# A change to a kernel

A Trainium2 kernel in raw Bass. Each change is traced through the code before it is run; then its result is given, and at the end why.

## The inputs

From the reference program:

~~~python
D_MODEL = 1024
BATCH = 1
SEQ = 512
DEPTH = 2
GRID_W = 64
CTX_LEN = 256
D_MIX = D_MODEL
GROUP_W = D_MIX // 4
HEAD_DIM = 64
NA_HEADS = GROUP_W // HEAD_DIM
NA_WIN_ROWS = 8
NA_WIN_COLS = 16
CONV_CH = GROUP_W
CONV_K = 31
GQA_Q_HEADS = GROUP_W // HEAD_DIM
GQA_KV_HEADS = GQA_Q_HEADS // 2
DIFF_HEADS = 4
DIFF_QK_DIM = GROUP_W // (2 * DIFF_HEADS)
DIFF_V_DIM = 2 * DIFF_QK_DIM
N_EXPERTS = 16
D_EXPERT = D_MODEL
EC_CAPACITY_FACTOR = 2
Q_BLOCK = 128
ROPE_BASE = 10000.0
EPS = 1e-6
IN_SPLITS = (
    NA_HEADS * HEAD_DIM, NA_HEADS * HEAD_DIM, NA_HEADS * HEAD_DIM,
    2 * CONV_CH,
    GQA_Q_HEADS * HEAD_DIM, GQA_KV_HEADS * HEAD_DIM, GQA_KV_HEADS * HEAD_DIM,
    2 * DIFF_HEADS * DIFF_QK_DIM, 2 * DIFF_HEADS * DIFF_QK_DIM, DIFF_HEADS * DIFF_V_DIM,
)
D_IN = sum(IN_SPLITS)
IN_OFFSETS = tuple(int(v) for v in np.cumsum(IN_SPLITS)[:-1])
kernel_name = "hybrid_parallel_group_diffusion_block"
~~~

The reference program's inputs, by name, type and shape:

~~~text
x: float32 [1, 512, 1024]
c: float32 [1, 1024]
ctx: float32 [1, 256, 1024]
c_ctx: float32 [1024]
norm1_g: float32 [2, 1024]
w_mod: float32 [2, 1024, 6144]
b_mod: float32 [2, 6144]
w_in: float32 [2, 1024, 2560]
na_rpb: float32 [2, 4, 15, 31]
conv_dw_w: float32 [2, 31, 256]
conv_dw_b: float32 [2, 256]
conv_ln_g: float32 [2, 256]
conv_ln_b: float32 [2, 256]
conv_pw_w: float32 [2, 256, 256]
conv_pw_b: float32 [2, 256]
gqa_qn_g: float32 [2, 64]
gqa_kn_g: float32 [2, 64]
diff_lq1: float32 [2, 32]
diff_lk1: float32 [2, 32]
diff_lq2: float32 [2, 32]
diff_lk2: float32 [2, 32]
diff_norm_g: float32 [2, 64]
w_out: float32 [2, 1024, 1024]
norm2_g: float32 [2, 1024]
w_router: float32 [2, 1024, 16]
w_gate: float32 [2, 16, 1024, 1024]
w_up: float32 [2, 16, 1024, 1024]
w_down: float32 [2, 16, 1024, 1024]
final_g: float32 [1024]
~~~

## The kernel

This version passes the check below. Parts that the changes do not touch are left out, as marked.

~~~python
from contextlib import ExitStack
import math
import numpy as np
import concourse.bass as bass
from concourse import mybir
F32 = mybir.dt.float32
I32 = mybir.dt.int32
U32 = mybir.dt.uint32
ALU = mybir.AluOpType
ACT = mybir.ActivationFunctionType
AX = mybir.AxisListType
P = 128
D = 1024
KD = D // P
LAT, CTX = 512, 256
TOK = LAT + CTX
TL, TC = LAT // P, CTX // P
# ... lines 18 to 32 left out
PAIRS = E // 2
# ... lines 34 to 49 left out
for _name, _n in (("ident", P), ("ones_d", P), ("ones_c", P), ("ones_h", P), ("swap32", P), ("swap16", P),
                  ("mask", MASK_N), ("eps", 1), ("pick", 4)):
# ... lines 52 to 67 left out
N_EX, N_PT = 8, 2
PT_AT = WORK_AT
EX_AT = PT_AT + N_PT * 2 * TOK
# ... lines 71 to 92 left out
def program(nc, a, out):
    ctx = ExitStack()
    with ctx:
        def sb(name, shape):
            return ctx.enter_context(nc.sbuf_tensor(name, shape, F32))
# ... lines 98 to 112 left out
        rsum = sb("rsum", [P, 16])
        rows_l = ctx.enter_context(nc.sbuf_tensor("rows_l", [P, PAIRS], I32))
        rows_c = ctx.enter_context(nc.sbuf_tensor("rows_c", [64, PAIRS], I32))
        add_l = ctx.enter_context(nc.sbuf_tensor("add_l", [64, E], I32))
# ... lines 117 to 122 stand in the diff
        def view(at, *shape, parts=P):
            n = int(np.prod(shape))
            v = arena[0:parts, at:at + n]
            if len(shape) == 2:
# ... lines 127 to 130 left out
        def sm(l, name):
            lo, hi = SMALL[name]
            return small[:, l, lo:hi]
        def cst(name, parts=P):
# ... lines 135 to 140 stand in the diff
        val = view(V_AT, 6, 640)
        acc, th, z = view(ACC_AT, 2, ACCW), view(TH_AT, 2, TOK), view(Z_AT, 2, ZW)
        a_raw = arena[:, ACC_AT:ACC_AT + 2 * TOK].rearrange("p (a b) -> p a b", b=TOK)
        tab = view(TAB_AT, 4, LAT)
# ... lines 145 to 148 left out
        ex = view(EX_AT, N_EX, TOK)
# ... lines 150 to 156 left out
        rk = view(RK_AT, 4, P, parts=TK)
        wrk, top = view(WRK_AT, LAT, parts=TK), view(VAL_AT, 64, parts=TK)
# ... lines 159 to 162 left out
        s_ctx, yc = view(XC_AT, CTX), view(EX_AT + 3 * TOK, D)
        y_two = u[:, :, :].rearrange("p k t -> p (k t)")[:, 4 * D:6 * D].rearrange("p (e d) -> p e d", d=D)
        yrl, yrc = y_two[0:64, :, :], y_two[64:96, :, :]
        y_back = u[:, :, :].rearrange("p k t -> p (k t)").rearrange("p (t d) -> p t d", d=D)
# ... lines 167 to 171 left out
        rank_t = view(SLOT_AT + 64, 64, parts=E).bitcast(U32)
        HE_L = (HE_AT, NINTH_AT + KD * BLK)
        he_of = [[view(HE_L[l] + i * KD * 64, KD, 64) for i in range(3 - l)] for l in range(LAYERS)]
        h_tok_of = [[view(at_ + i * 512, 512) for i in range(3 - l)] for l, at_ in enumerate((HTOK_AT, YL_AT))]
        xe_of = [[view(XE_AT + i * KD * 192, KD, 192) for i in range(2)], [view(HE_L[1] + 2 * KD * 64, KD, P)] * 2]
        assert HE_L[1] + 2 * KD * 64 + KD * P <= YL_AT
# ... lines 178 to 189 stand in the diff
                SINCE[n] = n_
                sig[n, 0] = sig[n, 1] = ctx.enter_context(nc.semaphore(n))
        def since(n, l):
            return l * SINCE[n]
        per_layer = "tap e_clear u_st e_s e_g e_xmm e_xev e_gu e_tanh e_h e_dn e_y e_sc e_acc self".split()
        for n in ("e_ht", "e_hev", "e_cgu"):
            sig[n] = ctx.enter_context(nc.semaphore(n))
        at_sem = {n: ctx.enter_context(nc.semaphore("at_" + n))
                  for n in "s_mm s_max s_exp s_rec p_norm t_mm t_act t_dve o_mm o_ev self s_half".split()}
# ... lines 199 to 201 left out
        def parts_of(l, second=False):
            both = [(0, LAT, 0), (LAT, CTX, 1)]
            return both[:1] if (l and second) else both
# ... lines 205 to 208 left out
        STREAM += [("bias", 0)] + [("mod", m) for m in range(8, 13)]
        STREAM += [("out", 0, 0), ("out", 0, 1)] + [("mod", m) for m in range(13, 2 * MOD_BLOCKS)]
        STREAMS = [STREAM, [("in", 1, b) for b in range(IN_BLOCKS)] + [("bias", 1)] + [("out", 1, b) for b in range(OUT_BLOCKS)]]
# ... lines 212 to 238 left out
        def values(i):
            return [("v", i, t) for t in range(TL + TC)]
# ... lines 241 to 245 left out
        P_STEPS += [("blk", 3), ("t", 10), ("c_mean",)] + values(1)[:3] + [("c_sq",)] + values(1)[3:5] + [("c_var",)]
# ... lines 247 to 285 left out
        for l in range(LAYERS):
            at_l = Attention()
            at_l.base = dict(totals)
            tiles = [("lat", t) for t in range(TL)] + [("ctx", t) for t in range(TC if l == 0 else 0)]
# ... lines 290 to 336 left out
        def _(sp):
# ... lines 338 to 349 left out
            for l in range(LAYERS):
                for key in STREAMS[l]:
# ... lines 352 to 355 left out
                    elif key[0] == "bias":
# ... lines 357 to 361 left out
                for j in range(12 * PAIRS):
# ... lines 363 to 369 left out
                    elif j < 9 and s == 6:
                        sp.wait_ge(sig["u_st", l], 16 * (TL + (TC if l == 0 else 0)))
                    elif j < 9 and s == 7:
                        sp.wait_ge(sig["ut_ev", l], since("ut_ev", l) + 2 * (TL + (TC if l == 0 else 0)))
                    fill(at["exp", l] + j, a["w_exp"][l, j // 12, j % 12])
            for k in range(KD):
                sp.wait_ge(sig["fin_out"], k + 1)
# ... lines 377 to 379 left out
        def _(pe):
# ... lines 381 to 409 left out
            def mod_pick(m, bank, tok, c0=256):
                pe.wait_ge(sig["mod_cp"], m + 1)
                for x in range(2):
                    mm = pe.matmul(ps[:, bank, c0 + 4 * x:c0 + 4 + 4 * x], tok[:, P * x:P * x + P], cst("pick"),
                                   start=True, stop=True)
                mm.then_inc(sig["mod_pk"], 1)
            def modulation(ms):
                for m in ms:
                    mod_products(m, mod_bank(m))
                    if m > ms[0]:
# ... lines 420 to 444 stand in the diff
                for step in P_STEPS:
                    what = step[0]
                    if what == "blk":
# ... lines 448 to 451 left out
                        if blk == 0:
                            pe.wait_ge(sig["n1_root", l], since("n1_root", l) + 1)
                    elif what == "t":
                        kind, _, ct, _ = T_TILES[step[1]]
                        if nt >= 2:
                            pe.wait_ge(sig["t_ev", l], since("t_ev", l) + nt - 1)
                        b = 2 * (nt % 2)
                        halves = [(0, LAT, b)] + ([(LAT, CTX, b + 1)] if t_width(l, kind) > LAT else [])
# ... lines 460 to 464 left out
                        nt += 1
                        pay()
                        now = (at["in", l, blk], sig["t_mm", l], since("t_mm", l) + nt)
                    elif what == "v":
                        _, c0, cn, _ = V_COLS[step[1]]
                        t = step[2]
                        if nv == 2 * (TL + TC):
# ... lines 472 to 474 left out
                        for k in range(KD):
                            if nv == 0:
                                pe.wait_ge(sig["n1_u", l], since("n1_u", l) + k + 1)
                            elif nv == TL:
# ... lines 479 to 489 left out
                    elif what == "c_mean":
                        pe.wait_ge(sig["tap", l], 2 * TAPS)
                        for j in range(2):
                            for t0, n, c in pc:
                                s0 = t0 + (2 * HALO if c else 0)
                                mm = pe.matmul(ps[:, 6 + c, 0:n], cst("ones_c"), acc[:, j, s0:s0 + n],
                                               start=j == 0, stop=j == 1)
                        mm.then_inc(sig["c_mean", l], 1)
                    elif what == "c_var":
                        pe.wait_ge(sig["c_sq", l], since("c_sq", l) + 2)
                        for j in range(2):
                            for t0, n, c in pc:
                                mm = pe.matmul(ps[:, 6 + c, 0:n], cst("ones_c"), tmp[j][:, t0:t0 + n],
                                               start=j == 0, stop=j == 1)
                        mm.then_inc(sig["c_var", l], 1)
                    elif what == "c_pw":
                        co = step[1]
                        if co == 0:
                            pe.wait_ge(sig["c_act", l], since("c_act", l) + 1)
# ... lines 509 to 557 left out
                for _, what, i in sorted(steps):
# ... lines 559 to 580 left out
                    elif what == "turn":
# ... lines 582 to 592 left out
                        for x, y in enumerate(blocks_):
                            p, e = at_l.heads[h0 + y // n]
                            mm = pe.transpose(ps[:, 3 + i % 4, P * x:P * x + P],
                                              ex[:, (2 * p + e) % N_EX, P * (y % n):P * (y % n) + P], cst("ident"))
# ... lines 597 to 620 left out
                wp = parts_of(0)[:2 - l]
                if l == 0:
                    pe.wait_ge(sig["mod_ev"], MOD_N[0])
                for i in range(2):
                    pe.wait_ge(sig["dn_sq", l], since("dn_sq", l) + i + 1)
                    for t0, n, c in wp:
                        mm = pe.matmul(ps[:, 2 * i + c, 0:n], cst("ones_h"), ex[:, i, t0:t0 + n], start=True, stop=True)
                    mm.then_inc(sig["dn_mm", l], 1)
                pe.wait_ge(sig["c_y", l], since("c_y", l) + 1)
                def out_products(i, ks):
                    for k in ks:
                        for t0, n, c in wp:
# ... lines 633 to 635 left out
                for i in range(KD):
# ... lines 637 to 645 left out
                    mm = out_products(i, range(6 if i < 2 else 0, KD))
                    mm.then_inc(sig["o_mm", l], 1)
                    pay()
                    if ct == 3:
# ... lines 650 to 662 stand in the diff
                        mod_products(m, 4 + m % 2)
                    pay()
                    for m in MOD_N:
                        mod_pick(m, 4 + m % 2, MOD_TOK["out"][m % 2])
                nt = TL + (TC if l == 0 else 0)
                wr = small[:, l, SMALL["router"][0]:SMALL["b_mod"][1]]
                for gs in ((0, 1), (2,))[:nt // 2 - 1]:
# ... lines 670 to 677 left out
                for x in range(2):
                    mm = pe.transpose(ps[:, 3, P * x:P * x + 16 * nt], rt[0:16 * nt, P * x:P * x + P],
                                      cst("ident", 16 * nt)[:, 0:16 * nt])
                mm.then_inc(sig["r_mm", l], 1)
# ... lines 682 to 684 left out
                for x in range(2 * nt):
                    if x == UT_FIRST:
                        pe.wait_ge(sig["r_aff", l], since("r_aff", l) + 1)
                        for t in range(nt):
                            mm = pe.transpose(ps[0:E, t // 4, P * (t % 4):P * (t % 4) + P], lg[:, t, :], cst("ident"))
                        mm.then_inc(sig["r_tr", l], 1)
                    if x >= 2:
                        pe.wait_ge(sig["ut_ev", l], since("ut_ev", l) + x - 1)
                    for y in range(4):
                        mm = pe.transpose(ps[:, 4 + x % 2, P * y:P * y + P],
                                          u[:, 4 * (x % 2) + y, P * (x // 2):P * (x // 2) + P], cst("ident"))
# ... lines 696 to 707 left out
                for x in range(4 if both else 2):
                    mm = pe.transpose(ps[:, 3, tk * x:tk * x + tk], rk[0:tk, x, :], cst("ident", tk)[:, 0:tk])
                mm.then_inc(sig["r_ptr", l], 1)
                pe.wait_ge(sig["ut_ev", l], since("ut_ev", l) + 2 * nt)
# ... lines 712 to 720 left out
                def gather(buf, cnt, groups=range(4)):
                    pe.wait_ge(sig["e_g", l], (cnt + 1) * (32 if both else 16))
                    for g0 in groups[::2]:
                        pe.wait_ge(sig["e_xev", l], cnt * 4 + g0)
                        for y in range(4):
                            d0, bank, c0 = P * (2 * g0 + y), 6 + y // 2, XW * (y % 2)
                            mm = pe.transpose(ps[:, bank, c0:c0 + P], xt[:, d0:d0 + P], cst("ident"))
# ... lines 728 to 756 left out
                def y_fill(n):
                    if n == 0:
                        pe.wait_ge(sig["y_back"], 16 * (TL + TC))
# ... lines 760 to 849 left out
                if both:
                    pe.wait_ge(sig["e_s", l], 1)
                    pe.wait_ge(sig["e_y", l], DN * PAIRS + DN // 2)
                    for dt in range(KD):
                        if dt == KD // 2:
                            pe.wait_ge(sig["e_y", l], DN * (PAIRS + 1))
                        pe.wait_ge(sig["e_acc", l], FILLS - 1 + dt)
# ... lines 857 to 866 stand in the diff
            act.activation(cond_t[:], cond[:], ACT.Tanh, scale=0.5).then_inc(sig["cond_tanh"], 1)
            def mod_copy(m, bank, tok):
                act.wait_ge(sig["mod_mm"], m + 1)
# ... lines 870 to 875 stand in the diff
                        if k >= 3:
                            act.wait_ge(sig["n2_add", l], since("n2_add", l) + k - 2)
                        act.activation(ex[:, k % 2 if k else 3, 0:t1], h[:, k, 0:t1], ACT.Square).then_inc(sig["n2_sq", l], 1)
                        continue
                    if k >= 2:
                        act.wait_ge(sig["n1_mm", l], since("n1_mm", l) + k - 1)
                    if l:
                        act.wait_ge(sig["e_acc", l - 1], FILLS + k + 1)
                    act.activation(ex[:, k % 2, 0:t1], h[:, k, 0:t1], ACT.Square).then_inc(sig["n1_sq", l], 1)
                if which == "n2":
# ... lines 886 to 892 stand in the diff
                if which == "n2" and l == 0:
                    for m in MOD_N:
                        mod_copy(m, 4 + m % 2, MOD_TOK["out"][m % 2])
                sh = 0 if which == "n1" else 24
                for t0, n, c in parts:
                    for k in range(KD):
                        act.wait_ge(sig[which + "_pre", l], since(which + "_pre", l) + KD * c + k + 1)
                        act.activation(u[:, k, t0:t0 + n], u[:, k, t0:t0 + n], ACT.Identity,
                                       bias=mod[:, l, sh + k, c:c + 1]).then_inc(sig[which + "_u", l], 1)
            for l in range(LAYERS):
# ... lines 903 to 906 left out
                norm("n1", l, parts_of(l))
                act.wait_ge(sig["n1_u", l], since("n1_u", l) + 2 * KD)
                nt = nv = 0
                pc = parts_of(0)[:2 - l]
                wc = pc[-1][0] + pc[-1][1]
                for step in P_STEPS:
                    what = step[0]
                    if what == "t":
                        kind, _, _, dst = T_TILES[step[1]]
                        wd = t_width(l, kind)
                        src = bank2(2 * (nt % 2), wd)
                        act.wait_ge(sig["t_mm", l], since("t_mm", l) + nt + 1)
# ... lines 919 to 922 left out
                        else:
                            scale = {"nq": HD ** -0.5, "dq": DQ ** -0.5}.get(kind, 1.0)
                            last = act.activation(qk[:, dst, 0:wd], src, ACT.Copy, scale=scale)
                        last.then_inc(sig["t_ev", l], 1)
                        nt += 1
# ... lines 928 to 933 left out
                    elif what == "c_sq":
                        act.wait_ge(sig["c_cent", l], since("c_cent", l) + 1)
# ... lines 936 to 940 left out
                    elif what == "c_var":
                        act.wait_ge(sig["c_var", l], since("c_var", l) + 1)
                        act.activation(tmp[2][:, 0:wc], bank2(6, wc), ACT.Sqrt,
                                       bias=cst("eps")).then_inc(sig["c_root", l], 1)
# ... lines 945 to 951 left out
                    elif what == "c_pw":
                        co = step[1]
                        act.wait_ge(sig["c_pw", l], since("c_pw", l) + co + 1)
                        act.activation(conv_y[:, co, 0:wc], bank2(6, wc), ACT.Identity, scale=0.5,
                                       bias=sm(l, "pw_b")[:, co:co + 1]).then_inc(sig["c_out", l], 1)
# ... lines 957 to 960 left out
                    elif what == "hn":
# ... lines 962 to 964 left out
                        act.activation(hn_tmp[i][:, 0:wd], bank2(HN_BANK[i], wd), ACT.Sqrt,
                                       bias=cst("eps")).then_inc(sig["hn_root", l], 1)
# ... lines 967 to 978 left out
                for _, what, i in sorted(steps):
# ... lines 980 to 983 left out
                    elif what == "exp":
                        kn = keys(at_l.pairs[i // 2])
                        act.wait_ge(s["s_max"], s0["units"] + i + 1)
                        act.activation(ex[:, i % N_EX, 0:kn], ex[:, i % N_EX, 0:kn], ACT.Exp, scale=-1.0,
                                       bias=negmax[:, i % 16:i % 16 + 1],
# ... lines 989 to 1004 left out
                for i in range(2):
                    act.activation(ex[:, i, 0:wc], u[:, 6 + i, 0:wc], ACT.Square).then_inc(sig["dn_sq", l], 1)
                for i in range(2):
                    act.wait_ge(sig["dn_mm", l], since("dn_mm", l) + i + 1)
                    act.activation(ex[:, i, 0:wc], bank2(2 * i, wc), ACT.Sqrt, bias=cst("eps")).then_inc(sig["dn_root", l], 1)
                act.wait_ge(sig["dn_done", l], since("dn_done", l) + 2)
                norm("n2", l, parts_of(l, True))
                nt = TL + (TC if l == 0 else 0)
                act.wait_ge(sig["r_cp", l], since("r_cp", l) + 1)
                act.activation(lg[:, 0:nt, :], lg[:, 0:nt, :], ACT.Exp).then_inc(sig["r_exp", l], 1)
                for x in range(2 * nt):
                    if x == UT_FIRST:
                        act.wait_ge(sig["r_tr", l], since("r_tr", l) + 1)
# ... lines 1018 to 1043 left out
                act.wait_ge(sig["ut_ev", l], since("ut_ev", l) + 2 * nt)
# ... lines 1045 to 1047 left out
                for pp in range(PAIRS // 2):
                    for half_p in range(2):
# ... lines 1050 to 1062 left out
                        def take_y(dh, i):
                            act.wait_ge(sig["e_dn", l], pp * (2 * DN) + DN * half_p + (DN // 2) * dh + i + 1)
                            final = both and 2 * pp + half_p + 1 == PAIRS
                            if both and dh == 0 and i == 0 and not final:
                                act.wait_ge(sig["e_addl"], pp * 64 + 32 * half_p)
                            elif both and dh == 0 and i == 2 and not final:
                                act.wait_ge(sig["e_addc"], pp * 64 + 32 * half_p)
                            elif not both:
                                act.wait_ge(sig["e_sc", l], pp * 16 + 8 * half_p)
                            for c in range(2):
                                c0 = 512 * dh + 256 * c
                                if final and i == 2:
# ... lines 1075 to 1079 left out
                                if both and i < 2 and not final:
# ... lines 1081 to 1083 left out
                                if both and not final:
# ... lines 1085 to 1103 left out
                            take_gather(1 - half_p, pp * 2 + half_p + 1, range(2))
                        for i in range(1, NI):
                            take_y(0, i)
                        if more:
# ... lines 1108 to 1120 stand in the diff
            def link(ins, key):
                selfs[key] = selfs.get(key, 0) + 1
                ins.then_inc(sig[key], 1)
                dve.wait_ge(sig[key], selfs[key])
            dve.wait_ge(sig["loaded"], 48)
            for l in range(LAYERS):
                lv = sm(l, "lam").rearrange("p (a b) -> p a b", b=DQ)
                for i in range(2):
                    dve.tensor_tensor_reduce(ex[:, i, 0:DQ], lv[:, 2 * i, :], lv[:, 2 * i + 1, :], 1.0, 0.0, ALU.mult,
# ... lines 1130 to 1132 left out
            link(dve.scalar_tensor_tensor(cond[:], cond_t[:], 1.0, cond[:], ALU.add, ALU.mult), "self0")
            link(dve.tensor_scalar(cond[:], cond[:], 0.5, None, ALU.mult), "self0")
            dve.tensor_copy(cond_w[:, :, :].rearrange("p k (r c) -> p k r c", c=2),
                            cond[:].unsqueeze(2).to_broadcast([P, KD, 16, 2])).then_inc(sig["cond_done"], 1)
# ... lines 1137 to 1156 left out
            def make_gain(l, i):
                g = sm(l, ("norm1", "norm2")[i]).rearrange("p (k c) -> p k c", c=2)
                dve.scalar_tensor_tensor(gain[:, i, :, :], mod[:, l, 24 * i + 8:24 * i + 16, :], 1.0, g, ALU.add,
                                         ALU.mult).then_inc(sig["gain_done"], 1)
                dve.wait_ge(sig["gain_done"], 2 * l + i + 1)
            def invert(l, part):
                t0, n, c = part
# ... lines 1164 to 1176 stand in the diff
                    dve.wait_ge(sig["n1_root", 0], 1)
                    for part in parts_of(0):
                        invert(0, part)
                    modulation(range(4))
# ... lines 1181 to 1184 left out
                norm("n1", l, parts_of(l), inverted=l == 0)
                link(dve.tensor_scalar(qn_s[:, 0:1], sm(l, "qn"), HD ** -0.5, None, ALU.mult), me)
                link(dve.tensor_scalar(qn_s[:, 1:2], sm(l, "dn"), 1.0 - LAM_INIT[l], None, ALU.mult), me)
# ... lines 1188 to 1194 left out
                pc = parts_of(0)[:2 - l]
                dve.wait_ge(sig["z_zero", l], since("z_zero", l) + 1)
                if l == 0:
                    dve.wait_ge(sig["y_zero"], 16)
                for j in range(2):
                    dve.wait_ge(sig["t_ev", l], since("t_ev", l) + place("t", 6 + j) + 1)
                    for t0, n, c in pc:
# ... lines 1202 to 1206 left out
                        last = dve.scalar_tensor_tensor(zj, tj, 1.0, aj, ALU.add, ALU.mult)
                    last.then_inc(sig["z_done", l], 1)
                n = ACCW if l == 0 else LAT
                taps = sm(l, "taps").rearrange("p (j t) -> p j t", t=TAPS)
                dve.wait_ge(sig["z_done", l], since("z_done", l) + 2)
                for j in range(2):
                    dve.tensor_scalar(acc[:, j, 0:n], z[:, j, 0:n], taps[:, j, 0:1], sm(l, "dw_b")[:, j:j + 1], ALU.mult,
                                      ALU.add).then_inc(sig["tap", l], 1)
                with dve.Fori(1, TAPS) as i:
                    for j in range(2):
                        dve.wait_ge(sig["tap", l], i * 2 + j - 1)
                        dve.scalar_tensor_tensor(acc[:, j, 0:n], z[:, j, bass.ds(i, n)], taps[:, j, bass.ds(i, 1)],
                                                 acc[:, j, 0:n], ALU.mult, ALU.add).then_inc(sig["tap", l], 1)
                dve.wait_ge(sig["c_mean", l], since("c_mean", l) + 1)
                for t0, n, c in pc:
                    s0 = t0 + (2 * HALO if c else 0)
                    last = dve.tensor_tensor(acc[:, :, s0:s0 + n], acc[:, :, s0:s0 + n],
                                             ps[:, 6 + c, 0:n].unsqueeze(1).to_broadcast([P, 2, n]), ALU.subtract)
                last.then_inc(sig["c_cent", l], 1)
                wc = pc[-1][0] + pc[-1][1]
                dve.wait_ge(sig["c_root", l], since("c_root", l) + 1)
                link(dve.reciprocal(tmp[2][:, 0:wc], tmp[2][:, 0:wc]), me)
                for j in range(2):
                    for t0, n, c in pc:
                        s0 = t0 + (2 * HALO if c else 0)
                        link(dve.scalar_tensor_tensor(acc[:, j, s0:s0 + n], acc[:, j, s0:s0 + n], sm(l, "ln_g")[:, j:j + 1],
                                                      tmp[2][:, t0:t0 + n], ALU.mult, ALU.mult), me)
                        last = dve.tensor_scalar(acc[:, j, s0:s0 + n], acc[:, j, s0:s0 + n], sm(l, "ln_b")[:, j:j + 1], None,
# ... lines 1235 to 1242 left out
                last.then_inc(sig["c_act", l], 1)
                def head_norm(i):
# ... lines 1245 to 1249 left out
                    dve.scalar_tensor_tensor(qk[:, tile, 0:wd], qk[:, tile, 0:wd], gcol, hn_tmp[i][:, 0:wd], ALU.mult,
                                             ALU.mult).then_inc(sig["hn_done", l], 1)
                def rotate(i):
# ... lines 1253 to 1255 left out
                    dve.tensor_tensor(t, ps[:, 2 * (i % 2), :], tab[:, tb + 1, :], ALU.mult).then_inc(sig["rp_done", l], 1)
# ... lines 1257 to 1284 left out
                for _, what, i in sorted(steps, key=lambda x: x[0]):
                    if what == "top":
# ... lines 1287 to 1298 left out
                        if kind == "N" and where == "lat":
                            if p < 8:
                                dve.wait_ge(sig["bias_done", l], since("bias_done", l) + 1)
# ... lines 1302 to 1310 left out
                        if i == 2 * last_biased + 1:
                            dve.wait_ge(s["s_max"], s0["units"] + i + 1)
                            dve.sem_inc(used[slot_of[at["bias", l]]], 1)
                    elif what == "inverse":
                        p, x = i
                        kind = at_l.pairs[p][0]
                        if kind == "D":
# ... lines 1318 to 1324 left out
                            dve.scalar_tensor_tensor(e0, e1, rsum[:, c + 1:c + 2], e0, ALU.mult, ALU.add).then_inc(s["s_rec"], 1)
                        else:
                            c = (2 * p + x) % 16
                            dve.wait_ge(s["s_exp"], s0["units"] + 2 * p + x + 1)
                            dve.reciprocal(rsum[:, c:c + 1], sums[:, c:c + 1]).then_inc(s["s_rec"], 1)
# ... lines 1330 to 1341 left out
                for i in range(2):
                    dve.wait_ge(sig["dn_root", l], since("dn_root", l) + i + 1)
                    link(dve.reciprocal(ex[:, i, 0:wc], ex[:, i, 0:wc]), me)
                    dve.scalar_tensor_tensor(u[:, 6 + i, 0:wc], u[:, 6 + i, 0:wc], qn_s[:, 1:2], ex[:, i, 0:wc], ALU.mult,
                                             ALU.mult).then_inc(sig["dn_done", l], 1)
                for i in range(KD):
# ... lines 1348 to 1352 left out
                    if 0 < i < KD - 1:
# ... lines 1354 to 1357 left out
                        dve.tensor_tensor(ex[:, 3, 0:wd], ex[:, 3, 0:wd], ex[:, i % 2, 0:wd], ALU.add).then_inc(sig["n2_add", l], 1)
# ... lines 1359 to 1366 left out
                nt = TL + (TC if l == 0 else 0)
                dve.wait_ge(sig["r_grp", l], since("r_grp", l) + 1)
                dve.tensor_copy(rt[0:16 * nt, :], ps[0:16 * nt, 2, 0:256]).then_inc(sig["r_cpy", l], 1)
                dve.wait_ge(sig["r_mm", l], since("r_mm", l) + 1)
# ... lines 1371 to 1376 left out
                dve.tensor_tensor(lgv, lgv, mx6[:, 0:nt].unsqueeze(2).to_broadcast([P, nt, E]),
                                  ALU.subtract).then_inc(sig["r_cp", l], 1)
                dve.wait_ge(sig["r_exp", l], since("r_exp", l) + 1)
                link(dve.tensor_reduce(mx6[:, 0:nt], lgv, AX.X, ALU.add), me)
                link(dve.reciprocal(mx6[:, 0:nt], mx6[:, 0:nt]), me)
                dve.tensor_tensor(lgv, lgv, mx6[:, 0:nt].unsqueeze(2).to_broadcast([P, nt, E]),
                                  ALU.mult).then_inc(sig["r_aff", l], 1)
# ... lines 1384 to 1428 left out
                else:
                    dve.wait_ge(sig["iota_ld"], 32)
# ... lines 1431 to 1439 left out
                for pp in range(PAIRS // 2):
                    for half_p in range(2):
# ... lines 1442 to 1445 left out
                        for i in range(NI):
                            dve.wait_ge(sig["e_tanh", l], pp * (2 * NI) + NI * half_p + i + 1)
                            dve.scalar_tensor_tensor(h_tok[i], h_tok[i], 1.0, ps[:, 2 * i, :], ALU.add,
                                                     ALU.mult).then_inc(sig["tap", l], 1)
# ... lines 1450 to 1455 left out
                            dve.scalar_tensor_tensor(h_tok[i], h_tok[i], gate, ps[:, 2 * i + 1, :], ALU.mult,
                                                     ALU.mult).then_inc(sig["e_h", l], 1)
                        if both and 2 * pp + half_p + 1 == PAIRS:
                            dve.wait_ge(sig["iota_ld"], 16)
                            dve.tensor_scalar(s_of[0], iota_of[0], slot_l[:, PAIRS - 1:PAIRS], None, ALU.is_equal)
                            dve.memset(yc[64:P, :], 0.0)
                            dve.tensor_scalar(s_ctx, iota_of[0][:, 0:CTX], slot_c[:, PAIRS - 1:PAIRS], None,
                                              ALU.is_equal).then_inc(sig["e_s", l], 1)
                        for dt in range(0 if both else KD):
                            dve.wait_ge(sig["e_sc", l], pp * 16 + 8 * half_p + dt + 1)
                            dve.scalar_tensor_tensor(h[:, dt, 0:LAT], ps[:, 6 + dt % 2, :], mod[:, l, 40 + dt, 0:1],
                                                     h[:, dt, 0:LAT], ALU.mult, ALU.add).then_inc(sig["e_acc", l], 1)
                def add_to(dt, c, src):
                    t0, n = ((0, LAT), (LAT, CTX))[c]
                    return dve.scalar_tensor_tensor(h[:, dt, t0:t0 + n], src, mod[:, l, 40 + dt, c:c + 1], h[:, dt, t0:t0 + n],
                                                    ALU.mult, ALU.add)
                for n in range(FILLS if both else 0):
# ... lines 1473 to 1475 left out
                    else:
                        for x in range(2):
                            last = add_to(2 * (n - KD) + x, 1, ps[:, 6 + n % 2, CTX * x:CTX * x + CTX])
# ... lines 1479 to 1481 left out
                for dt in range(KD if both else 0):
                    dve.wait_ge(sig["e_sc", l], FILLS + dt + 1)
                    add_to(dt, 0, ps[:, 6 + dt % 2, :])
# ... lines 1485 to 1494 stand in the diff
            for l in range(LAYERS):
                pool.wait_ge(sig["n1_pre", l], since("n1_pre", l) + 2 * KD)
                pool.memset(z[:, :, :], 0.0).then_inc(sig["z_zero", l], 1)
                if l == 0:
                    pool.wait_ge(sig["z_zero", l], 1)
                    zeros = arena[:, Z_AT:Z_AT + D].unsqueeze(1).to_broadcast([P, TL + TC, D])
                    pool.dma_start(y_rows.rearrange("(p t) d -> p t d", p=P), zeros).then_inc(sig["y_zero"], 16)
                pool.dma_start(tab[:, :, :], a["tables"]).then_inc(sig["tables", l], 16)
                pool.dma_start(pw[:], a["pw"][l]).then_inc(sig["layer_in", l], 16)
                n = at["bias", l]
                pool.wait_ge(filled[slot_of[n]], 16 * (turn_of[n] + 1))
                btv = bias_table(l).rearrange("p (h x r) -> p h x r", h=4, r=ROWS)
                for h4 in range(4):
                    last = pool.tensor_tensor(btv[:, h4, :, :], btv[:, h4, :, :],
                                              cst("mask").unsqueeze(2).to_broadcast([P, MASK_N, ROWS]), ALU.add)
                last.then_inc(sig["bias_done", l], 1)
                at_l, s, s0 = A[l], at_sem, A[l].base
                for hd, (p, x) in enumerate(at_l.heads):
# ... lines 1513 to 1515 left out
                    e0, c0 = ex[:, (2 * p + x) % N_EX, 0:kn], (2 * p + x) % 16
                    pool.tensor_scalar(e0, e0, rsum[:, c0:c0 + 1], None, ALU.mult).then_inc(s["p_norm"], 1)
                nt = TL + (TC if l == 0 else 0)
                pool.wait_ge(sig["n2_pre", l], since("n2_pre", l) + KD * len(parts_of(l, True)))
# ... lines 1520 to 1522 left out
                else:
                    pool.dma_start(iota, a["iota"]).then_inc(sig["iota_ld"], 16)
                pool.wait_ge(sig["u_st", l], 16 * nt)
# ... lines 1526 to 1535 left out
                def add_rows(p):
                    for e in range(2):
                        pool.wait_ge(sig["e_y", l], 6 * (p + 1) + 4 + e)
                        if p or e:
                            pool.wait_ge(sig["e_addl"], 16 * (2 * p + e))
                        pool.indirect_dma_start(y_rows[:, :], bass.IndirectOffsetOnAxis(add_l[:, 2 * p + e:2 * p + e + 1], 0),
                                                yrl[:, e, :], None, compute_op=ALU.add).then_inc(sig["e_addl"], 16)
                    for e in range(2):
                        pool.wait_ge(sig["e_y", l], 6 * (p + 1) + 6)
                        if p or e:
                            pool.wait_ge(sig["e_addc"], 16 * (2 * p + e))
                        pool.indirect_dma_start(y_rows[:, :], bass.IndirectOffsetOnAxis(add_c[:, 2 * p + e:2 * p + e + 1], 0),
                                                yrc[:, e, :], None, compute_op=ALU.add).then_inc(sig["e_addc"], 16)
                take_rows(0)
                if both:
                    pool.wait_ge(sig["r_slot", l], since("r_slot", l) + 1)
                    pool.wait_ge(sig["y_zero"], 16)
# ... lines 1553 to 1556 left out
                if both:
                    pool.wait_ge(sig["e_xmm", l], 4 * PAIRS)
                    pool.dma_start(iota_of[0], a["iota"]).then_inc(sig["iota_ld"], 16)
                    pool.wait_ge(sig["e_addl"], 32 * (PAIRS - 1))
                    pool.wait_ge(sig["e_addc"], 32 * (PAIRS - 1))
                    pool.wait_ge(used[7], turn_of[LAST_7] + 1)
                    for t in range(TL + TC):
                        pool.dma_start(y_back[:, t, :], y_rows[P * t:P * t + P, :]).then_inc(sig["y_back"], 16)
# ... lines 1565 to 1667 left out
~~~

## The check

Each version is built for the chip and then run in the instruction-level simulator with its race detector on. The run must end, and the outputs must be finite and agree with the reference within bounds. A version can fail by a data race, a semaphore race, a deadlock, NaN or inf, wrong values, a read of memory that it has not written, or a refusal by the build. The simulator fills memory that was never written with NaN and refuses most reads of bytes that still belong to an earlier tile.

## Change 1, to the kernel above

~~~diff
--- before.py
+++ after.py
@@ -117,6 +117,7 @@
         add_c = ctx.enter_context(nc.sbuf_tensor("add_c", [32, E], I32))
         ranks = ctx.enter_context(nc.sbuf_tensor("ranks", [TK, 64], U32))
         mx6 = sb("mx6", [P, 8])
+        inv_t = mx6
         ps = ctx.enter_context(nc.psum_tensor("ps", [P, 8, 512], F32))
         y_rows = nc.dram_tensor("y_rows", [TOK, D], F32, kind="Internal").ap()
         u_rows = nc.dram_tensor("u_rows", [TOK, D], F32, kind="Internal").ap()
@@ -135,6 +136,8 @@
             lo, hi = CONST[name]
             return const[0:parts, lo:hi]
         psf = ps[:, :, :].rearrange("p b n -> p (b n)")
+        def spread_to(c):
+            return ps[:, 0, CTX:CTX + CTX] if c else ps[:, 1, 0:LAT]
         def bank2(b, n=TOK):
             return psf[:, 512 * b:512 * b + n]
         qk = view(QK_AT, 11, TOK)
@@ -178,12 +181,12 @@
         filled = [ctx.enter_context(nc.semaphore(f"filled{s}")) for s in range(9)]
         used = [ctx.enter_context(nc.semaphore(f"used{s}")) for s in range(9)]
         names = ("loaded x_loaded stored cond_tanh cond_done mod_mm mod_cp mod_pk mod_ev self0 gain_done lam_dot lam_exp fin_mm fin_sq "
-                 "fin_root fin_rinv fin_out y_zero iota_ld y_back e_addl e_addc").split()
+                 "fin_root fin_rinv fin_rb fin_out y_zero iota_ld y_back e_addl e_addc").split()
         sig = {n: ctx.enter_context(nc.semaphore(n)) for n in names}
         SINCE = {}
         for names_, n_ in (("n1_sq n1_mm n2_sq o_mm o_ev", 8), ("n2_add", 6), ("n2_mm", 1), ("n1_pre n1_u n2_pre n2_u", 16), ("t_mm t_ev", 15),
                            ("v_mm v_ev", 18), ("z_done c_sq c_lin c_tanh c_pw c_out dn_sq dn_mm dn_root dn_done", 2),
-                           ("n1_root n2_root z_zero c_mean c_cent c_var c_root c_act bias_done r_mm r_cp r_exp r_aff r_tr "
+                           ("n1_root n1_inv n1_rb n2_root n2_inv n2_rb z_zero c_mean c_cent c_var c_root c_act bias_done r_mm r_cp r_exp r_aff r_tr "
                             "r_afft r_rank r_ptr r_rows r_slot c_y r_grp r_cpy", 1), ("tables layer_in", 16), ("hn_sq hn_mm hn_root hn_done", 3),
                            ("rp_mm rp_done rp_add", 7),   ("ut_mm ut_ev", 12)):
             for n in names_.split():
@@ -420,25 +423,38 @@
                         mod_pick(m - 1, mod_bank(m - 1), MOD_TOK["start"][(m - 1) % 4])
                 pay()
                 mod_pick(ms[-1], mod_bank(ms[-1]), MOD_TOK["start"][ms[-1] % 4])
-            def norm_sum(which, l, parts, ks=range(KD)):
+            def token_sums(squares, tiles, start, stop):
+                for t in range(tiles):
+                    mm = pe.matmul(ps[:, 0, 4 * t:4 * t + 4], squares[:, P * t:P * t + P], cst("ones_d")[:, 0:4],
+                                   start=start and t == 0, stop=stop and t == tiles - 1)
+                return mm
+            def norm_sum(l, ks=range(KD)):
                 for k in ks:
-                    pe.wait_ge(sig[which + "_sq", l], since(which + "_sq", l) + k + 1)
-                    for t0, n, c in parts:
+                    pe.wait_ge(sig["n1_sq", l], since("n1_sq", l) + k + 1)
+                    if l:
+                        mm = token_sums(ex[:, k % 2, :], TL + TC, k == 0, k == KD - 1)
+                    for t0, n, c in parts_of(0)[:0 if l else 2]:
                         mm = pe.matmul(ps[:, c, 0:n], cst("ones_d"), ex[:, k % 2, t0:t0 + n],
                                        start=k == 0, stop=k == KD - 1)
-                    mm.then_inc(sig[which + "_mm", l], 1)
+                    mm.then_inc(sig["n1_mm", l], 1)
             def final_sum(k):
                 pe.wait_ge(sig["fin_sq"], k + 1)
-                pe.matmul(ps[:, 0, :], cst("ones_d"), ex[:, k % 2, 0:LAT], start=k == 0,
-                          stop=k == KD - 1).then_inc(sig["fin_mm"], 1)
+                token_sums(ex[:, k % 2, :], TL, k == 0, k == KD - 1).then_inc(sig["fin_mm"], 1)
+            def spread(tiles):
+                for t in range(tiles):
+                    mm = pe.transpose(spread_to(t // TL)[:, P * (t % TL):P * (t % TL) + P],
+                                      inv_t[:, t:t + 1].to_broadcast([P, P]), cst("ident"))
+                return mm
             pe.wait_ge(sig["loaded"], 48)
             for l in range(LAYERS):
                 if l == 0:
-                    norm_sum("n1", l, parts_of(l))
+                    norm_sum(l)
                     pe.wait_ge(sig["cond_done"], 1)
                     modulation(range(4))
                 else:
                     pe.wait_ge(sig["e_acc", 0], FILLS + KD)
+                    pe.wait_ge(sig["n1_inv", l], 1)
+                    spread(TL + TC).then_inc(sig["n1_rb", l], 1)
                 nt = nv = 0
                 pc = parts_of(0)[:2 - l]
                 now = None
@@ -650,13 +666,20 @@
                         owed.append((at["out", l, blk], sig["o_mm", l], since("o_mm", l) + i + 1))
                 pay()
                 pe.wait_ge(sig["n2_add", l], since("n2_add", l) + KD - 2)
-                for t0, n, c in wp:
+                for t0, n, c in wp[:0 if l else 2]:
                     pe.matmul(ps[:, c, 0:n], cst("ones_d"), ex[:, 3, t0:t0 + n], start=True, stop=False)
+                if l:
+                    token_sums(ex[:, 3, :], TL, True, False)
                 pe.wait_ge(sig["n2_sq", l], since("n2_sq", l) + KD)
-                for t0, n, c in wp:
+                for t0, n, c in wp[:0 if l else 2]:
                     mm = pe.matmul(ps[:, c, 0:n], cst("ones_d"), ex[:, (KD - 1) % 2, t0:t0 + n], start=False, stop=True)
+                if l:
+                    mm = token_sums(ex[:, (KD - 1) % 2, :], TL, False, True)
                 mm.then_inc(sig["n2_mm", l], 1)
                 pay()
+                if l:
+                    pe.wait_ge(sig["n2_inv", l], 1)
+                    spread(TL).then_inc(sig["n2_rb", l], 1)
                 if l == 0:
                     pe.wait_ge(sig["o_ev", l], KD)
                     for m in MOD_N:
@@ -857,10 +880,12 @@
                         pe.matmul(ps[:, 2 + 2 * (dt % 2), 0:CTX], yc[:, P * dt:P * dt + P], s_ctx, start=True, stop=True)
                         pe.matmul(ps[:, 6 + dt % 2, :], yl[:, P * dt:P * dt + P], s_of[0], start=True,
                                   stop=True).then_inc(sig["e_sc", l], 1)
-                        norm_sum("n1", 1, parts_of(1), {4: (0, 1), 5: (2, 3), 6: (4,), 7: (5,)}.get(dt, ()))
-                    norm_sum("n1", 1, parts_of(1), (6, 7))
+                        norm_sum(1, {4: (0, 1), 5: (2, 3), 6: (4,), 7: (5,)}.get(dt, ()))
+                    norm_sum(1, (6, 7))
             for k in (KD - 2, KD - 1):
                 final_sum(k)
+            pe.wait_ge(sig["fin_rinv"], 1)
+            spread(TL).then_inc(sig["fin_rb"], 1)
         @block.scalar
         def _(act):
             act.wait_ge(sig["loaded"], 48)
@@ -870,6 +895,9 @@
                 act.activation(tok, ps[:, bank, 0:256], ACT.Copy).then_inc(sig["mod_cp"], 1)
             def norm(which, l, parts):
                 t1 = parts[-1][0] + parts[-1][1]
+                nt = t1 // P
+                if which == "n1" and l:
+                    act.activation(inv_t[:, 7:8], cst("eps"), ACT.Sqrt)
                 for k in range(KD):
                     if which == "n2":
                         act.wait_ge(sig["o_ev", l], since("o_ev", l) + k + 1)
@@ -886,7 +914,10 @@
                     act.wait_ge(sig["n2_mm", l], since("n2_mm", l) + 1)
                 else:
                     act.wait_ge(sig["n1_mm", l], since("n1_mm", l) + KD)
-                act.activation(ex[:, 2, 0:t1], bank2(0, t1), ACT.Sqrt, bias=cst("eps")).then_inc(sig[which + "_root", l], 1)
+                to, sums_ = ex[:, 2, 0:t1], bank2(0, t1)
+                if l:
+                    to, sums_ = inv_t[:, 0:nt], ps[:, 0, 0:4 * nt].rearrange("p (t x) -> p t x", x=4)[:, :, 0]
+                act.activation(to, sums_, ACT.Sqrt, bias=cst("eps")).then_inc(sig[which + "_root", l], 1)
                 if which == "n1" and l == 0:
                     for m in range(4):
                         mod_copy(m, mod_bank(m), MOD_TOK["start"][m])
@@ -1108,13 +1139,15 @@
                             take_gather(1 - half_p, pp * 2 + half_p + 1, range(2, 4))
                         for i in range(NI):
                             take_y(1, i)
+            act.activation(inv_t[:, 7:8], cst("eps"), ACT.Sqrt)
             for k in range(KD):
                 act.wait_ge(sig["e_acc", LAYERS - 1], 8 * (PAIRS - 1) + k + 1)
                 if k >= 2:
                     act.wait_ge(sig["fin_mm"], k - 1)
                 act.activation(ex[:, k % 2, 0:LAT], h[:, k, 0:LAT], ACT.Square).then_inc(sig["fin_sq"], 1)
             act.wait_ge(sig["fin_mm"], KD)
-            act.activation(ex[:, 2, 0:LAT], ps[:, 0, :], ACT.Sqrt, bias=cst("eps")).then_inc(sig["fin_root"], 1)
+            act.activation(inv_t[:, 0:TL], ps[:, 0, 0:4 * TL].rearrange("p (t x) -> p t x", x=4)[:, :, 0], ACT.Sqrt,
+                           bias=cst("eps")).then_inc(sig["fin_root"], 1)
         @block.vector
         def _(dve):
             selfs = {}
@@ -1164,13 +1197,18 @@
                 link(dve.reciprocal(ex[:, 2, t0:t0 + n], ex[:, 2, t0:t0 + n]), ("self", l))
             def norm(which, l, parts, inverted=False):
                 dve.wait_ge(sig[which + "_root", l], since(which + "_root", l) + 1)
+                if l:
+                    nt = (parts[-1][0] + parts[-1][1]) // P
+                    dve.reciprocal(inv_t[:, 0:nt], inv_t[:, 0:nt]).then_inc(sig[which + "_inv", l], 1)
+                    dve.wait_ge(sig[which + "_rb", l], 1)
                 i = 0 if which == "n1" else 1
                 for t0, n, c in parts:
-                    if not inverted:
+                    if not inverted and l == 0:
                         invert(l, (t0, n, c))
                     for k in range(KD):
                         dve.scalar_tensor_tensor(u[:, k, t0:t0 + n], h[:, k, t0:t0 + n], gain[:, i, k, c:c + 1],
-                                                 ex[:, 2, t0:t0 + n], ALU.mult, ALU.mult).then_inc(sig[which + "_pre", l], 1)
+                                                 spread_to(c) if l else ex[:, 2, t0:t0 + n], ALU.mult,
+                                                 ALU.mult).then_inc(sig[which + "_pre", l], 1)
             for l in range(LAYERS):
                 me = ("self", l)
                 if l == 0:
@@ -1485,10 +1523,10 @@
                     add_to(dt, 1, ps[:, 2 + 2 * (dt % 2), 0:CTX]).then_inc(sig["e_acc", l], 1)
                 dve.wait_ge(sig["e_acc", l], FILLS + KD if both else 8 * PAIRS)
             dve.wait_ge(sig["fin_root"], 1)
-            dve.reciprocal(ex[:, 2, 0:LAT], ex[:, 2, 0:LAT]).then_inc(sig["fin_rinv"], 1)
-            dve.wait_ge(sig["fin_rinv"], 1)
+            dve.reciprocal(inv_t[:, 0:TL], inv_t[:, 0:TL]).then_inc(sig["fin_rinv"], 1)
+            dve.wait_ge(sig["fin_rb"], 1)
             for k in range(KD):
-                dve.scalar_tensor_tensor(u[:, k, 0:LAT], h[:, k, 0:LAT], sm(0, "final")[:, k:k + 1], ex[:, 2, 0:LAT], ALU.mult,
+                dve.scalar_tensor_tensor(u[:, k, 0:LAT], h[:, k, 0:LAT], sm(0, "final")[:, k:k + 1], spread_to(0), ALU.mult,
                                          ALU.mult).then_inc(sig["fin_out"], 1)
         @block.gpsimd
         def _(pool):
~~~

### Trace

1. Hunks in order.
- `inv_t = mx6` aliases a [P,8] SBUF tile. `spread_to(c)` is bank 1 columns 0:512 for c=0 and bank 0 columns 256:512 for c=1.
- Five semaphores are added: `n1_inv`, `n1_rb`, `n2_inv`, `n2_rb`, `fin_rb`.
- PE: `token_sums` writes bank 0 columns 0:4·tiles, `norm_sum` and `final_sum` use it, and `spread` transposes broadcast columns of `inv_t`.
- PE, layer 1: it waits for `n1_inv`, spreads 6 tiles, and signals `n1_rb`. The n2 path does the same with 4 tiles.
- PE tail: it waits for `fin_rinv`, spreads 4 tiles, and signals `fin_rb`.
- ACT: Sqrt into `inv_t[:, 7:8]`, and the roots go to `inv_t[:, 0:nt]` for layer 1 and the final norm.
- DVE: a small reciprocal, a wait on the rb semaphore, then `spread_to` as the PSUM operand.

2. Arithmetic of `token_sums`. The stationary operand is `squares[:, P*t:P*t+P]` and the moving one is `ones_d[:, 0:4]`, so row i of the output holds the mean contribution of token 128t+i, four times over. For t=0 the columns are 0:4, and for t=5 they are 20:24. ACT reads `ps[:, 0, 0:24]` as (t x) with x=4 at index 0, which gives columns 0, 4, ..., 20. That is [P,6] into `inv_t[:, 0:6]`. The layouts agree.

3. Do the columns accumulate correctly with one `start`? At k=0, t=0 the flag clears the bits over the whole 2 KiB bank. The matmuls for t=1..5 carry `start=False`, find their own bits clear and overwrite. At k=1 every column has its bit set and adds. At k=7 the same holds, with `stop` only at t=5. The Trainium skill's page on PSUM names this idiom as valid for groups on disjoint columns. For n2 in layer 1, the `ex[:, 3, :]` call starts with (True, False) and the `(KD-1)%2` call continues with (False, True). The chain is whole.

4. Could something clear bank 0 while the layer-0 tail is accumulating? The surrounding products go to banks 2 or 4 and to 6 or 7 (`ps[:, 2 + 2*(dt%2)]`, `ps[:, 6 + dt%2]`). With dt=4 the square indices are 0,1; dt=7 takes 5; the trailing call takes 6,7. All eight are covered once, so `n1_mm` rises by 8. No printed product enters bank 0.

5. Meaning of `spread`. The input is `inv_t[:, t:t+1]` broadcast to [P,P]. Its transpose has element [i,j] = inv_t[j,t], which puts the token's factor on every partition. t=0..3 land in bank 1 at 0,128,256,384. t=4,5 give c=1 and columns 256 and 384 of bank 0. `spread_to(1)` is [P,256], matching n=CTX. A zero step within a partition is an ordinary free-dimension step. PE reads only SBUF here and writes only PSUM. The fp32 transpose writes four-byte words.

6. Handshake for n1 in layer 1. The shared semaphores start at 0, and layer 0 increments neither `n1_inv` nor `n1_rb`, since both sit behind `if l`. Their single increments give 1, and the waits ask for 1, although `since` would give an offset of 1. The chain is ACT root (`n1_root` to 2), DVE reciprocal (`n1_inv` 1), PE spread (`n1_rb` 1), DVE reads. PE already issued `norm_sum(1, (6, 7))` before waiting, so ACT can reach 8 more on `n1_mm`. No cycle appears. For n2, PE signals `n2_mm` and calls `pay()` before it waits for `n2_inv`, also without a cycle. At the end `fin_mm` 8, `fin_root`, `fin_rinv`, `fin_rb` run in line.

7. Who else touches `mx6`? Printed routing uses are columns 0:nt on DVE, at most 6. Layer 0's last read ends with `r_aff`; PE waits for it before `r_tr`, and ACT waits for `r_tr`, long before the layer-1 root. In layer 1 the n2 spread's read of columns 0:4 is finished at `n2_rb`, which DVE awaits before the routing overwrites them. The final root comes after the expert phase. Column 7 is written only by ACT in the printed lines and never read. The ACT root for n2 follows ACT's `n1_u` work, which follows `n1_rb`, so PE's earlier read is also over. The alias holds.

8. Is bank 1 or 0 overwritten or collided with while DVE reads it? This is a new hazard, because the factor used to lie in `ex[:, 2]`. The first "t" step uses b=0, thus bank 0, and bank 1 too only where `t_width(l, kind) > LAT`. The printed PE wait at block 0 is only `n1_root`, which does not cover DVE's reads. The value steps hold the `n1_u` waits: nv=0 waits for k+1, and a second set begins at `nv == TL`. ACT takes no step before `n1_u` reaches `since + 2*KD`, which requires all 16 `n1_pre` increments. The order of the first steps and the value banks are in lines left out. The printed waits place value tiles before any t tile, as no t wait on `n1_u` is printed, and values interleave with conv sums in 6,7. A context value tile waiting for all 16 closes banks 0 and 1. What remains is only the unseen bank of the first value tiles.

9. n2 in layer 1: DVE reads bank 1 for eight k. Printed PE targets afterwards include banks 2 and 3 (`rt` and its transposes), 4,5, and 6,7 (`gather`); bank 0 is used by the `r_tr` transposes after `r_aff`, which DVE issues after its norm. No printed line reaches bank 1 early. In the final norm nothing follows the spread.

10. Before each spread: bank 1's last readers in layer 0 precede `e_acc` FILLS+KD, which PE awaits. In bank 0 the ACT read of the sums precedes `n1_root`, hence `n1_inv`. The final spread waits for `fin_rinv`, which follows DVE's wait on all of `e_acc` and ACT's root. The first final sum begins in bank 0 at unchanged positions in code that is left out.

11. DVE operands: `h` in SBUF, one tensor in PSUM and a [P,1] scalar. One PSUM tensor input is allowed. ACT's `cst("eps")` is loaded behind the `loaded` wait. Slices `[:0 if l else 2]` give an empty list for layer 1, and `mm` is set by `token_sums` there. Counted printed semaphores come to about 144 plus 5.

12. Weighing: no printed line gives a fault. The riskiest new access is DVE's read of `spread_to` in banks 0 and 1 while projections begin; the `n1_u` waits in the value steps, along with ACT's `2 * KD` wait, cover it. The remaining doubt lies in the unseen value banks. The forecast is that the version passes.

Verdict before the run: it passes the check (chance of passing: 85 in 100).

### Result

The version passed the check.

## Why change 1 passed

A near version deadlocked:

~~~text
DeadlockException: Deadlock detected!
simulate(): machine quiescent with 42 timeline(s) still parked — deadlock:
  core 0 I-13299: parked on SemWait { wait: SyncWait { sync_type: semaphore, id: 149, ant_name: Some("n1_pre"), wait_mode: sem_ge_imm, wait_value: Some(17), wait_reg: None }, receive_overhead_ns: 8 }
  core 0 I-15347: parked on SemWait { wait: SyncWait { sync_type: semaphore, id: 169, ant_name: Some("n1_rb"), wait_mode: sem_ge_imm, wait_value: Some(2), wait_reg: None }, receive_overhead_ns: 7 }
[cut]
~~~

From that version to this one:

~~~diff
--- before.py
+++ after.py
@@ -454,5 +454,5 @@
                 else:
                     pe.wait_ge(sig["e_acc", 0], FILLS + KD)
-                    pe.wait_ge(sig["n1_inv", l], since("n1_inv", l) + 1)
+                    pe.wait_ge(sig["n1_inv", l], 1)
                     spread(TL + TC).then_inc(sig["n1_rb", l], 1)
                 nt = nv = 0
@@ -679,5 +679,5 @@
                 pay()
                 if l:
-                    pe.wait_ge(sig["n2_inv", l], since("n2_inv", l) + 1)
+                    pe.wait_ge(sig["n2_inv", l], 1)
                     spread(TL).then_inc(sig["n2_rb", l], 1)
                 if l == 0:
@@ -1201,5 +1201,5 @@
                     nt = (parts[-1][0] + parts[-1][1]) // P
                     dve.reciprocal(inv_t[:, 0:nt], inv_t[:, 0:nt]).then_inc(sig[which + "_inv", l], 1)
-                    dve.wait_ge(sig[which + "_rb", l], since(which + "_rb", l) + 1)
+                    dve.wait_ge(sig[which + "_rb", l], 1)
                 i = 0 if which == "n1" else 1
                 for t0, n, c in parts:
~~~

The likeliest break is the layer-1 handshake. `sig[n, 0] = sig[n, 1]` makes one semaphore serve both layers, and `since` returns `l * SINCE[n]`, an offset that fits only a signal layer 0 also raised. The increments of `n1_inv`, `n1_rb`, `n2_inv` and `n2_rb` all sit under `if l`. Each semaphore therefore reaches 1 and never 2. This version waits for 1 in all four places.

The near version waited for `since(...) + 1`, which is 2 in layer 1. Its message shows exactly that on `n1_rb`: `wait_value: Some(2)`. The parked wait for `n1_pre` at 17 is ACT's first bias wait in layer 1 (16 + 1). It follows from DVE being stuck before its first layer-1 `n1_pre`. PE was likely parked at `n1_inv` for 2 as well, so `spread` never ran, but that part is cut. The n2 waits had the same fault and were never reached. The deciding rule comes from the code, and the message confirms it.

The packed sums hold too. `start=start and t == 0` clears bank 0 once, and later columns find their bits clear, which the Trainium skill's PSUM page allows for disjoint columns. PE's wait for `n1_inv`, after ACT's root, keeps the spread's writes to bank 0 off the read of the sums.

The trace in hindsight. The forecast was right. Step 6 decided it: it noted that both increments sit behind `if l`, that the count ends at 1, and that the `since` offset would have been 1 too many. The recount gives 144 semaphores before the five new ones, eight square indices covered once, and layer-1 columns 0 to 23 in bank 0.

Step 8 rested on left-out lines: the order of the first projection steps, the value banks, and the wait under `nv == TL`. The pass shows that the simulator's race detector found no conflict there, while those lines stay unseen. Step 10 left the first final sum open in the same way, and the simulated run found no fault there either. Neither is settled for a chip.

To carry over. When a new semaphore joins a family shared between layers with a per-layer offset, count the increments that each layer really makes; if a signal is raised in only one layer, its wait must not include the offset for the other.
